# A change to a kernel

A Trainium2 kernel in raw Bass. Each change is traced through the code before it is run; then its result is given, and at the end why.

## The inputs

From the reference program:

~~~python
D_MODEL = 1024
BATCH = 1
SEQ = 1024
DEPTH = 1
CHUNK = 64
Q_BLOCK = 128
A_HEADS = 8
A_HEAD_DIM = 64
B_Q_HEADS = 16
B_KV_HEADS = 2
B_GROUP = B_Q_HEADS // B_KV_HEADS
B_HEAD_DIM = 64
WINDOW = 128
WINDOW_CHUNKS = WINDOW // CHUNK
NUM_BUCKETS = 32
MAX_DISTANCE = 128
TOTAL_HEADS = A_HEADS + B_Q_HEADS
D_FF = 4 * D_MODEL
DEEPNORM_ALPHA = (2 * DEPTH) ** 0.25
DEEPNORM_BETA = (8 * DEPTH) ** -0.25
LN_EPS = 1e-5
NEG_INF = -1e30
A_QK_WIDTH = A_HEADS * 2 * A_HEAD_DIM
A_V_WIDTH = A_HEADS * 2 * A_HEAD_DIM
B_Q_WIDTH = B_Q_HEADS * B_HEAD_DIM
B_KV_WIDTH = B_KV_HEADS * B_HEAD_DIM
IN_WIDTH = 2 * A_QK_WIDTH + A_V_WIDTH + B_Q_WIDTH + 2 * B_KV_WIDTH + 2 * D_MODEL
kernel_name = 'hybrid_diffattn_swa_sink_gated_deepnorm'
_drawn_inputs = setup_inputs
def setup_inputs(seed: int = 0) -> dict:
    key = jax.random.key(seed)
    ks = jax.random.split(key, 24)
    nrm = jax.random.normal
    f_in = D_MODEL ** -0.5
    col_scale = jnp.concatenate([
        jnp.ones((2 * A_QK_WIDTH,)), jnp.full((A_V_WIDTH,), DEEPNORM_BETA),
        jnp.ones((B_Q_WIDTH + B_KV_WIDTH,)), jnp.full((B_KV_WIDTH,), DEEPNORM_BETA),
        jnp.ones((2 * D_MODEL,))]) * f_in
    return {
        'x': nrm(ks[0], (BATCH, SEQ, D_MODEL)),
        'ln_in_g': 1.0 + 0.02 * nrm(ks[1], (D_MODEL,)),
        'ln_in_b': 0.02 * nrm(ks[2], (D_MODEL,)),
        'rel_bias': 0.5 * nrm(ks[3], (NUM_BUCKETS, TOTAL_HEADS)),
        'w_in': nrm(ks[4], (DEPTH, D_MODEL, IN_WIDTH)) * col_scale,
        'lambda_q1': 0.1 * nrm(ks[5], (DEPTH, A_HEAD_DIM)),
        'lambda_k1': 0.1 * nrm(ks[6], (DEPTH, A_HEAD_DIM)),
        'lambda_q2': 0.1 * nrm(ks[7], (DEPTH, A_HEAD_DIM)),
        'lambda_k2': 0.1 * nrm(ks[8], (DEPTH, A_HEAD_DIM)),
        'subln_g': 1.0 + 0.02 * nrm(ks[9], (DEPTH, 2 * A_HEAD_DIM)),
        'sinks': 0.5 * nrm(ks[10], (DEPTH, B_Q_HEADS)),
        'w_branch_a': nrm(ks[11], (DEPTH, A_V_WIDTH, D_MODEL)) * (DEEPNORM_BETA * A_V_WIDTH ** -0.5),
        'w_branch_b': nrm(ks[12], (DEPTH, B_Q_WIDTH, D_MODEL)) * (DEEPNORM_BETA * B_Q_WIDTH ** -0.5),
        'w_out': nrm(ks[13], (DEPTH, D_MODEL, D_MODEL)) * (DEEPNORM_BETA * f_in),
        'ln1_g': 1.0 + 0.02 * nrm(ks[14], (DEPTH, D_MODEL)),
        'ln1_b': 0.02 * nrm(ks[15], (DEPTH, D_MODEL)),
        'w_ff1': nrm(ks[16], (DEPTH, D_MODEL, D_FF)) * (DEEPNORM_BETA * f_in),
        'w_ff2': nrm(ks[17], (DEPTH, D_FF, D_MODEL)) * (DEEPNORM_BETA * D_FF ** -0.5),
        'ln2_g': 1.0 + 0.02 * nrm(ks[18], (DEPTH, D_MODEL)),
        'ln2_b': 0.02 * nrm(ks[19], (DEPTH, D_MODEL)),
    }
def setup_inputs(seed=0):
    import zlib
    import numpy as np
    out = dict(_drawn_inputs(seed))
    spreads = {}
    factors = {'lambda_q1': 200.0,
     'lambda_k1': 5.041,
     'lambda_q2': 7.362,
     'lambda_k2': 8.0,
     'subln_g': 26.971,
     'sinks': 200.0,
     'w_branch_b': 14.882,
     'ln1_g': 7.881,
     'ln1_b': 7.885,
     'ln2_g': 24.738,
     'ln2_b': 24.024}
    for name, (base, spread) in spreads.items():
        noise = np.random.default_rng([zlib.crc32(name.encode()), seed]).standard_normal(out[name].shape)
        drawn = base * np.exp(spread * noise) if base else spread * noise
        out[name] = __import__('jax').numpy.asarray(drawn.astype(out[name].dtype))
    for name, factor in factors.items():
        out[name] = (out[name] * factor).astype(out[name].dtype)
    return out
~~~

## The kernel

This version passes the check below. Parts that the changes do not touch are left out, as marked.

~~~python
import math
from contextlib import ExitStack
import numpy as np
import concourse.bass as bass
from concourse import mybir
F32 = mybir.dt.float32
F32R = mybir.dt.float32r
ALU = mybir.AluOpType
ACT = mybir.ActivationFunctionType
P = 128
SEQ = 1024
DM = 1024
KT = DM // P
NT = SEQ // P
HALF = 512
CHUNK = 64
# ... lines 17 to 19 left out
B_PAIRS = B_HEADS // 2
# ... lines 21 to 23 left out
ALPHA = 2.0 ** 0.25
# ... lines 25 to 27 left out
SCALE = HD ** -0.5
# ... lines 29 to 31 left out
TILES = ([(k, h) for h in range(A_HEADS) for k in ("qa", "ka", "va")]
         + [("kb", 0), ("vb", 0)] + [("qb", j) for j in range(B_PAIRS)]
         + [(kind, c) for kind in ("gb", "mb", "ga", "ma") for c in range(KT)]
         + [("ff", n) for n in range(2 * FF_STEPS)])
TILE = {t: n for n, t in enumerate(TILES)}
FF0 = TILE[("ff", 0)]
FREED_BY_ACT = ("va", "vb", "ga", "gb")
# ... lines 39 to 41 left out
B_STEPS = B_PAIRS // 2 * NT
FIRST = 3
ORDER = [(_n, _half) for _half in range(2) for _n in range(FIRST)]
for _n, (_kind, _i) in enumerate(TILES):
    if _n < FIRST:
        continue
    if _kind != "qb":
        ORDER += [(_n, 0), (_n, 1)]
    elif _i % 2 == 0:
        ORDER += [(_n, 0), (_n + 1, 0), (_n, 1), (_n + 1, 1)]
POS = {o: g for g, o in enumerate(ORDER)}
LAST = [max(POS[(_n, 0)], POS[(_n, 1)]) for _n in range(len(TILES))]
B_GROUP = POS[(TILE[("qb", 0)], 1)]
def freed(kind_by_act, group):
    return sum((TILES[ORDER[g][0]][0] in FREED_BY_ACT) == kind_by_act for g in range(group + 1))
def count_of(kinds, group):
    return sum(TILES[ORDER[g][0]][0] in kinds for g in range(group + 1))
MLP_FREED = freed(False, 2 * FF0 - 1)
BATCHES = []
for _h in range(A_HEADS):
    for _i in range(NT):
        if _i > 0:
            BATCHES += [("pa", _h, _i - 1, b) for b in range(1 + (_i - 1) // 4)]
        elif _h > 0:
            BATCHES += [("pa", _h - 1, NT - 1, b) for b in range(2)]
        if _i == 1:
            BATCHES += [("va", _h, b) for b in range(2)]
BATCHES += [("pa", A_HEADS - 1, NT - 1, b) for b in range(2)]
BATCHES += [("vb", 0, b) for b in range(2)]
BATCHES += [("pb", s, b) for s in range(B_STEPS) for b in range(2 if s % NT else 1)]
BATCHES += [(kind, t, b) for kind in ("ya", "h1") for t in range(NT) for b in range(2)]
BATCH = {b: n for n, b in enumerate(BATCHES)}
# ... lines 74 to 79 stand in the diff
FF_ORDER = [(0, 0), (0, 1), (1, 1), (1, 0)]
U_SLOT = [0, 2, 3, 5]
PRODUCTS, QUARTER = 7, 4
PER_STEP = PRODUCTS * QUARTER
RING0 = 2 * NT
# ... lines 85 to 87 left out
U_TAIL = {(n, half): b for b, (n, half) in zip((0, 1, 2, 3, 4, 5, 6, 11), [(n + t, half) for n in (0, 2) for t, half in FF_ORDER])}
W2_TAIL = [7, 12, 9, 14]
def program(nc, x, ln_in_g, ln_in_b, rel_bias, w_in, lambda_q1, lambda_k1, lambda_q2, lambda_k2, subln_g, sinks,
# ... lines 91 to 96 left out
    with ExitStack() as ctx:
# ... lines 98 to 113 left out
        ident = sb("ident", [P, P])
# ... lines 115 to 117 left out
        ROWS = (slice(0, HD), slice(HD, P))
# ... lines 119 to 121 left out
        w_third = [y[1][:, 4 + part, :].rearrange("p (t c) -> p t c", t=KT) for part in range(2)]
# ... lines 123 to 126 left out
        pT_b = [[t[:, slot, 0:768] for t in y] for slot in (3, 6)]
        q_b = [t[:, 0:2, :].rearrange("p h (j q) -> p h j q", j=2) for t in y]
        s_b = mix[:, 0:2, :].rearrange("p s k -> p (s k)")[:, 0:1568].rearrange("p (s c k) -> p s c k", s=2, c=4)
# ... lines 130 to 146 left out
        (u, w2), (u_full, w2_full) = (
            [[t[:, :, :].rearrange("p s k -> p (s k)")[:, at:at + PRODUCTS * HALF].rearrange("p (s q) -> p s q", s=PRODUCTS) for t in pair]
             for at in (0, PRODUCTS * HALF)] for pair in (y, y_full))
# ... lines 150 to 172 left out
        neg_mean = small[:, 248:252]
        sink_b, neg_sink = (small[:, 160 + 16 * n:176 + 16 * n].rearrange("p (g c) -> p g c", c=4) for n in range(2))
        mx4, neg_max4, sums4, inv4 = (small[:, 192 + 8 * n:200 + 8 * n].rearrange("p (s c) -> p s c", s=2) for n in range(4))
        sq_sum = small[:, 72:136].rearrange("p (t h) -> p t h", h=A_HEADS)
        std = small[:, 256:260]
# ... lines 178 to 183 stand in the diff
        table_loaded = sem("table_loaded")
        gb_loaded = sem("gb_loaded")
        gb_turned = sem("gb_turned")
        h_turned = sem("h_turned")
        h_hi = sem("h_hi")
# ... lines 189 to 208 left out
        tr_hi = sem("tr_hi")
        tr_lo = sem("tr_lo")
        scores_done = sem("scores_done")
        scores_read = sem("scores_read")
# ... lines 213 to 216 left out
        pb_scaled = sem("pb_scaled")
# ... lines 218 to 272 left out
        def w_tile(n, part):
            return w_third[part] if n == FIRST - 1 else w[part][:, n % 2]
# ... lines 275 to 279 left out
        def w_source(kind, n):
            cols = {"qa": Q_A, "ka": K_A, "va": V_A, "kb": K_B, "vb": V_B, "ga": G_A, "gb": G_B}
            if kind == "qb":
                src = w_in[0].rearrange("(t p) c -> p t c", p=P)
                return [(w_raw[:, :, g * HD:(g + 1) * HD],
                         src[:, :, Q_B + (n + 8 * g) * HD:Q_B + (n + 8 * g + 1) * HD]) for g in range(2)]
# ... lines 286 to 289 left out
            if kind in cols:
                src = w_in[0, :, cols[kind] + n * P:cols[kind] + (n + 1) * P]
            elif kind == "ma":
                src = w_branch_a[0, :, n * P:(n + 1) * P]
            else:
                src = w_ff1[0, :, n * P:(n + 1) * P]
            src = src.rearrange("(t p) c -> p t c", p=P)
            return [(w_raw[:, g * 4:g * 4 + 4, :], src[:, g * 4:g * 4 + 4, :]) for g in range(2)]
# ... lines 298 to 300 left out
        def probs_tiles(batch):
# ... lines 302 to 305 left out
            if kind == "pb":
# ... lines 307 to 309 left out
                return [(j, p_b[:, s % 2, HALF + j * P:HALF + (j + 1) * P]) for j in range(2)]
            if kind in ("ya", "h1"):
                _, t, b = batch
                return [(n, res[:, t, (4 * b + n) * P:(4 * b + n + 1) * P]) for n in range(4)]
            src = vT
# ... lines 315 to 321 stand in the diff
                return [(pT[i % 2][part][:, 4 * b:4 * b + c, :], bank[:, 0:c, :])]
# ... lines 323 to 329 stand in the diff
            if kind == "vb":
                tiles = slice(4 * batch[2], 4 * batch[2] + 4)
                return ([(v_main[part].rearrange("p t (g e) -> p t g e", e=HD)[:, tiles, 0:3:2, :], bank.rearrange("p t (g e) -> p t g e", g=2))]
                        + [(v_side[part][g * HD:(g + 1) * HD, tiles, g * HD:(g + 1) * HD], bank[CHUNK:P, :, g * HD:(g + 1) * HD]) for g in range(2)])
            _, t, b = batch
            dst = hT if kind == "h1" else y
            return [(dst[part][:, 4 * b:4 * b + 4, t * P:(t + 1) * P], bank[:, :, :])]
        @block.sync
        def _(sp):
            def load_weights(n):
                if n >= 1:
                    sp.wait_ge(w_lo_done, n)
                for dst, src in w_source(*TILES[n]):
                    sp.dma_start(dst, src).then_inc(raw_loaded, 16)
            def constants(signal, *pairs):
                for dst, src in pairs:
                    sp.dma_start(dst, src).then_inc(signal, 16)
# ... lines 347 to 349 left out
            for t in range(NT):
                sp.dma_start(res[:, t, :], x[0, t * P:(t + 1) * P, :]).then_inc(x_loaded[t], 16)
                if t == 1:
                    constants(gb_loaded, (ident[:, :], identity), (gb_rows[0:KT], by_tile(ln_in_g)), (gb_rows[KT:2 * KT], by_tile(ln_in_b)))
# ... lines 354 to 366 left out
            def skewed(head, first, n):
                return bass.AP(bias_rows.tensor, head * P * LINE + NEAR + first, [[LINE - 1, P], [1, n]])
            def load_bias_a(h):
                if h >= 2:
                    sp.wait_ge(scores_read, SCORE[("a", h - 1, 0, 0, 0)])
# ... lines 372 to 375 left out
            def load_bias_b(g):
# ... lines 377 to 380 left out
                if g >= 2:
                    sp.wait_ge(scores_read, SCORE[("b", g - 1, 0, 0, 0)])
# ... lines 383 to 385 left out
            for n in range(2, FF0):
# ... lines 387 to 422 left out
                if kind == "ma" and i == 0:
                    sp.wait_ge(scores_read, SCORE[("b", B_STEPS // NT - 1, NT - 1, 1, 0)] + 1)
# ... lines 425 to 444 left out
            def load_w2(s, row):
# ... lines 446 to 449 left out
                at = s * 2 + row
                src = ff2[:, bass.ds(at if isinstance(s, int) else sp.snap(at), 1), :]
                sp.dma_start(w2_full[:, 5 * row:5 * row + 2, :], src.rearrange("p n (h c) -> p (n h) c", h=2)).then_inc(w2_loaded[row], 16)
# ... lines 453 to 496 left out
        def _(pe):
            def three(bank, lhs, rhs, start, stop):
                pe.matmul(bank, lhs[0], rhs[0], start=start, stop=False)
                pe.matmul(bank, lhs[0], rhs[1], start=False, stop=False)
                return pe.matmul(bank, lhs[1], rhs[0], start=False, stop=stop)
            def group(n, half, kts=range(KT)):
                g = POS[(n, half)]
                if kts[0] == 0:
                    pe.wait_ge(w_lo_done, n + 1)
                    if g >= 2:
                        act = TILES[ORDER[g - 2][0]][0] in FREED_BY_ACT
                        pe.wait_ge(freed_act if act else freed_dve, freed(act, g - 2))
                right = y if TILES[n][0] in ("ma", "mb") else hT
                for t in kts:
                    mm = three(GEMM[g % 2][:, :], [w_tile(n, part)[:, t, :] for part in range(2)],
                               [a[:, t, half * HALF:(half + 1) * HALF] for a in right], t == 0, t == KT - 1)
                    if n == FF0 - 1 and half == 1 and t < KT - 1:
                        mm.then_inc(y_freed, 1)
                if kts[-1] == KT - 1:
                    mm.then_inc(gemm_done, 1)
# ... lines 517 to 534 stand in the diff
            pe.wait_ge(gb_loaded, 3 * 16)
            pe.transpose(PV[:, 0:2 * KT], gb_rows, ident[0:2 * KT, 0:2 * KT]).then_inc(gb_turned, 1)
            def turn_tokens(n):
                half, kt = n // KT, n % KT
                if n >= 4:
                    pe.wait_ge(h_full_done, n - 3)
                for t in range(4):
                    if kt == 0:
                        pe.wait_ge(ln_done, 4 * half + t + 1)
                    mm = pe.transpose(TURN[n % 4][:, t * P:(t + 1) * P], res[:, 4 * half + t, kt * P:(kt + 1) * P], ident[:, :])
                mm.then_inc(h_turned, 1)
# ... lines 546 to 548 left out
            pe.matmul(SC[0][0:A_HEADS + B_HEADS, 0:LINE], table, onehot, start=True, stop=True).then_inc(line_done, 1)
            for n in range(KT):
# ... lines 551 to 553 left out
                group(0, 0, [n])
            for kt in (0, 4):
                group(1, 0, range(kt, kt + 4))
                for n in range(2):
                    turn_tokens(KT + kt // 2 + n)
            for kt in range(0, KT, 2):
                group(2, 0, range(kt, kt + 2))
                turn_tokens(KT + 4 + kt // 2)
            for kt in range(KT):
                pe.wait_ge(*turned_lo(KT + kt))
                group(0, 1, [kt])
            for n in (1, 2):
                group(n, 1)
            pe.wait_ge(line_sb_done, 1)
            def attend_a(h, i):
                n = h * NT + i
                pe.wait_ge(tr_lo, max(BATCH[("pa", h, i, i // 4)], BATCH[("va", h, 1)]) + 1)
                if n:
                    pe.wait_ge(pv_read, n)
                for t in range(i + 1):
                    pe.matmul(PV[:, 0:2 * P], pT[i % 2][0][:, t, :], v_a[:, t, :, :], start=t == 0, stop=False)
                    mm = pe.matmul(PV[:, 0:P], pT[i % 2][1][:, t, :], v_a[:, t, 0, :], start=False, stop=t == i)
                mm.then_inc(pv_done, 1)
            for h in range(A_HEADS):
                at = 0
                for i in range(NT):
# ... lines 580 to 582 left out
                    def block_a(c, i=i):
                        keys = slice(c * HALF, min((c + 1) * HALF, (i + 1) * P))
                        for m in range(2):
                            unit = SCORE[("a", h, i, m, c)]
                            if unit >= 3:
                                pe.wait_ge(scores_read, unit - 2)
                            for part in range(2):
                                mm = pe.matmul(SC[unit % 3][:, 0:keys.stop - keys.start], q_a[h % 2][m][part][:, i * P:(i + 1) * P],
                                               k_a[h % 2][m][:, keys], start=part == 0, stop=part == 1)
                            mm.then_inc(scores_done, 1)
# ... lines 593 to 595 left out
                    for piece in range(HALVES[i]):
                        group(*ORDER[6 * (h + 1) + at // 2], range(at % 2 * 4, at % 2 * 4 + 4))
                        at += 1
                        if piece == 0:
# ... lines 600 to 605 left out
                                    pe.wait_ge(probs_ready, probs_count(step - 1) + b + 1)
                                    transposes(("pa", (step - 1) // NT, (step - 1) % NT, b))
                            if step >= 2:
                                attend_a((step - 2) // NT, (step - 2) % NT)
                            if i == 1:
# ... lines 611 to 618 stand in the diff
                if i % 4 == 0:
                    pe.wait_ge(freed_dve, freed(False, POS[(TILE[("qb", 2 * g + 1)], half)]))
# ... lines 621 to 629 stand in the diff
                pe.wait_ge(tr_lo, BATCH[("pb", s, 1 if i else 0)] + 1)
                if s == 0:
                    pe.wait_ge(v_zero, 2)
                    pe.wait_ge(pv_read, A_HEADS * NT)
                else:
                    pe.wait_ge(ob_read, s)
                values = [[t[:, i, 0:P] for t in v_main], [t[:, i, CHUNK:192] for t in v_main]]
                if i:
                    values.append([t[:, i - 1, :] for t in v_side])
                for n, v in enumerate(values):
# ... lines 640 to 647 stand in the diff
                    pe.wait_ge(probs_ready, probs_count(A_HEADS * NT))
                    for b in range(2):
                        transposes(("pa", A_HEADS - 1, NT - 1, b))
                    attend_a(A_HEADS - 1, NT - 2)
                    continue
                if s == 1:
                    group_b(1)
                    attend_a(A_HEADS - 1, NT - 1)
                    pe.wait_ge(freed_act, freed(True, LAST[TILE[("vb", 0)]]))
# ... lines 657 to 669 stand in the diff
                for c in range(KT):
                    if kind == "a":
                        pe.wait_ge(y_rows, c + 1)
                        for b in range(2):
                            transposes(("ya", c, b))
                    for half in range(2):
                        if kind == "a" or c >= 2:
                            group(TILE[("g" + kind, c)], half)
                if kind == "a":
                    pe.wait_ge(tr_lo, BATCH[("ya", NT - 1, 1)] + 1)
                else:
                    pe.wait_ge(yb_lo, KT)
                for c in range(KT):
                    for half in range(2):
                        group(TILE[("m" + kind, c)], half)
            for at, n in enumerate(WO_ORDER):
                pe.wait_ge(merged_lo, 2 * n + 2)
                pe.wait_ge(*wo_split(n))
                for g in range(4):
                    t, half = g // 2, g % 2
                    mm = three(RING[g][:, :], [a[:, n, t * P:(t + 1) * P] for a in hT],
                               [a[:, n, half * HALF:(half + 1) * HALF] for a in y], at == 0, at == KT - 1)
                    if at == KT - 1:
                        mm.then_inc(ring_done, 1)
# ... lines 694 to 698 left out
            for t in range(2, NT):
                for half in range(2):
                    pe.wait_ge(ring_read, ring - 3)
                    for n in range(KT):
                        mm = three(RING[ring % 4][:, :], [a[:, n, t * P:(t + 1) * P] for a in hT],
                                   [a[:, n, half * HALF:(half + 1) * HALF] for a in y], n == 0, n == KT - 1)
                    mm.then_inc(ring_done, 1)
# ... lines 706 to 709 left out
            def hidden(s, k, kts=range(KT)):
                n, half = FF_ORDER[k]
                if kts[0] == 0:
# ... lines 713 to 716 left out
                for t in kts:
                    mm = three(GEMM[k % 2][:, :], [a[:, n, t, :] for a in w],
                               [a[:, t, half * HALF:(half + 1) * HALF] for a in hT], t == 0, t == KT - 1)
                if kts[-1] == KT - 1:
                    mm.then_inc(gemm_done, 1)
# ... lines 722 to 732 left out
            def last_result():
                pe.wait_ge(w2_lo, FAST * PRODUCTS + 8)
                for g in range(2 * NT):
# ... lines 736 to 739 left out
                    for n in range(4):
                        mm = three(RING8[g % 6][:, :], [a[:, U_TAIL[n, t // 4], t % 4 * P:(t % 4 + 1) * P] for a in y_block],
                                   [a[:, W2_TAIL[n] + half, :] for a in y_block], n == 0, n == 3)
                    mm.then_inc(ring_done, 1)
            pe.wait_ge(tr_lo, BATCH[("h1", 3, 1)] + 1)
# ... lines 745 to 747 left out
            pe.wait_ge(tr_lo, BATCH[("h1", NT - 1, 1)] + 1)
            for piece in range(1, 4):
                hidden(0, piece)
            result(0)
            with pe.Fori(1, FAST) as s:
                for piece in range(4):
                    hidden(s, piece)
                result(s)
            for s in (FAST, FAST + 1):
                for piece in range(4):
                    hidden(s, piece)
            last_result()
        @block.scalar
        def _(act):
# ... lines 762 to 770 left out
            def batch_hi(batch, scale=1.0):
                act.wait_ge(tr_done, BATCH[batch] + 1)
                for dst, src in batch_views(batch, 0):
                    ins = act.activation(dst, src, ACT.Copy, scale=scale)
                ins.then_inc(tr_hi, 1)
            def group_hi(n, half):
# ... lines 777 to 780 left out
                src = GEMM[g % 2][:, :]
                if kind == "qa":
                    for m in range(2):
                        ins = act.activation(q_a[h % 2][m][0][ROWS[m], cols], src[ROWS[m]], ACT.Copy, scale=SCALE)
                    ins.then_inc(qk_hi, 1)
                elif kind == "ka":
                    for m in range(2):
                        ins = act.activation(k_a[h % 2][m][ROWS[m], cols], src[ROWS[m]], ACT.Copy)
                    ins.then_inc(qk_hi, 1)
                elif kind == "qb":
                    act.activation(q_b[0][:, half, h % 2, :], src, ACT.Copy, scale=SCALE).then_inc(qk_hi, 1)
                elif kind == "kb":
                    act.activation(k_b[0][:, cols], src, ACT.Copy).then_inc(qk_hi, 1)
                elif kind in ("va", "vb"):
                    act.activation(vT[:, cols], src, ACT.Copy).then_inc(freed_act, 1)
                else:
                    act.activation(res[:, h, cols], src, ACT.Sigmoid).then_inc(freed_act, 1)
            def double_queries(h):
                act.wait_ge(qk_hi, count_of(("qa", "ka", "kb", "qb"), POS[(TILE[("qa", h)], 1)]))
                for m in range(2):
                    hi = q_a[h % 2][m][0]
                    ins = act.activation(hi[ROWS[1 - m]], hi[ROWS[m]].bitcast(F32), ACT.Copy)
                ins.then_inc(q_doubled, 1)
# ... lines 804 to 828 left out
            for n in range(KT):
# ... lines 830 to 833 left out
                if n == 3:
                    act.wait_ge(line_done, 1)
                    act.activation(line_sb, SC[0][0:A_HEADS + B_HEADS, 0:LINE], ACT.Copy).then_inc(line_sb_done, 1)
# ... lines 837 to 878 left out
            for h in range(A_HEADS):
                at = 0
                for i in range(NT):
# ... lines 882 to 884 left out
                    for piece in range(HALVES[i]):
                        done = ORDER[6 * (h + 1) + at // 2] if at % 2 else None
                        if done and i != 1:
                            group_hi(*done)
                        at += 1
                        if piece == 0:
# ... lines 891 to 906 left out
            def yb_high(c, rows_read):
                act.wait_ge(scores_done, SCORE[("b", rows_read // NT, rows_read % NT, 1, 0)] + 1)
                act.wait_ge(ob_read, (c // 2 + 1) * NT)
                act.activation(y[0][:, c, :], res[:, c, :], ACT.Copy).then_inc(yb_hi, 1)
            def gate_raw(n, half):
                act.wait_ge(gemm_done, POS[(n, half)] + 1)
                act.activation(res[:, TILES[n][1], half * HALF:(half + 1) * HALF], GEMM[POS[(n, half)] % 2][:, :], ACT.Copy).then_inc(freed_act, 1)
            def o_rows_b(s):
# ... lines 915 to 925 stand in the diff
                    e = act.activation(s_b[:, slot, c, first:193], s_b[:, slot, c, first:193], ACT.Exp,
                                       bias=neg_max4[:, slot, c:c + 1], accum_out=sums4[:, slot, c:c + 1])
                e.then_inc(exp_done, 1)
                if s == 0:
# ... lines 930 to 935 stand in the diff
                    act.wait_ge(side_zero, 2)
                    for b in range(2):
                        batch_hi(("vb", 0, b))
                    out_rows(A_HEADS * NT - 1, A_HEADS - 1, NT - 1)
                    store_rows(A_HEADS * NT - 1)
# ... lines 941 to 949 stand in the diff
                if s == B_STEPS - 4:
# ... lines 951 to 957 stand in the diff
            o_rows_b(B_STEPS - 1)
            gate_raw(TILE[("gb", 1)], 1)
            def out_hi(n):
                act.wait_ge(wo_loaded[n], 16)
                if n < KT - 1:
# ... lines 963 to 966 left out
            for kind in ("b", "a"):
                for c in range(KT):
# ... lines 969 to 971 left out
                    elif c >= 2:
                        act.wait_ge(ob_read, B_STEPS)
# ... lines 974 to 979 left out
                    if kind == "a":
                        act.wait_ge(tr_lo, BATCH[("ya", c, 1)] + 1)
# ... lines 982 to 1046 left out
            def u_tail_high(piece):
                b = U_TAIL[piece // 4 * 2 + FF_ORDER[piece % 4][0], FF_ORDER[piece % 4][1]]
                hidden_cut(FAST, piece, y_block_full[1][:, b, :])
                act.wait_ge(freed_dve, MLP_FREED + 4 * FAST + piece + 1)
# ... lines 1051 to 1062 left out
            for piece in (5, 6, 7):
                u_tail_high(piece)
# ... lines 1065 to 1067 left out
        def _(pool):
            splits = [0]
            def split_weights(upto):
                while splits[0] <= min(upto, len(TILES) - 1):
                    n = splits[0]
                    pool.wait_ge(w_hi_done, n + 1)
                    for at in range(0, KT, 2):
                        ins = pool.tensor_tensor(w_tile(n, 1)[:, at:at + 2], w_raw[:, at:at + 2, :], w_tile(n, 0)[:, at:at + 2].bitcast(F32), ALU.subtract)
                    ins.then_inc(w_lo_done, 1)
# ... lines 1077 to 1087 left out
            for n in [*range(KT - 1), *range(KT, 2 * KT)]:
                kt, cols = n % KT, slice(n // KT * HALF, (n // KT + 1) * HALF)
                pool.wait_ge(h_hi, n + 1)
                for at in range(0, HALF, HALF // 2):
                    half_cols = slice(cols.start + at, cols.start + at + HALF // 2)
                    ins = pool.tensor_tensor(hT[1][:, kt, half_cols], h_full[:, n % 4, at:at + HALF // 2], hT[0][:, kt, half_cols].bitcast(F32), ALU.subtract)
                ins.then_inc(h_lo, 1)
# ... lines 1095 to 1098 left out
            for n in range(FIRST, TILE[("qb", 1)] + 1):
                if n == TILE[("vb", 0)]:
# ... lines 1101 to 1105 left out
            def set_sink(s):
                pool.tensor_copy(s_b[:, s % 2, :, 192:193], sink_b[:, s // NT, :].unsqueeze(2)).then_inc(sink_set, 1)
            pool.wait_ge(tr_done, BATCH[("pa", A_HEADS - 1, NT - 2, 1)] + 1)
            set_sink(0)
            set_sink(1)
            for s in range(B_STEPS):
                slot = s % 2
                pool.wait_ge(inv_ready, A_HEADS * NT + s + 1)
                if s == 0:
                    pool.wait_ge(tr_done, BATCH[("pa", A_HEADS - 1, NT - 1, 1)] + 1)
                if s >= 2:
                    pool.wait_ge(tr_done, BATCH[("pb", s - 2, 1 if (s - 2) % NT else 0)] + 1)
                if s % NT:
                    pool.tensor_tensor(p_b[:, slot, HALF:768].rearrange("p (c k) -> p c k", c=4), s_b[:, slot, :, 0:CHUNK],
                                       inv4[:, slot, :].unsqueeze(2).broadcast_to([P, 4, CHUNK]), ALU.mult)
                pool.tensor_tensor(p_b[:, slot, 0:HALF].rearrange("p (c k) -> p c k", c=4), s_b[:, slot, :, CHUNK:192],
                                   inv4[:, slot, :].unsqueeze(2).broadcast_to([P, 4, P]), ALU.mult).then_inc(pb_scaled, 1)
                if s == 0:
                    pool.wait_ge(pv_done, A_HEADS * NT)
                    for part in range(2):
                        pool.memset(v_main[part][:, :, HD:P].bitcast(F32), 0.0).then_inc(v_zero, 1)
                if s + 2 < B_STEPS:
# ... lines 1128 to 1132 left out
            for n in WO_POOL:
                pool.wait_ge(wo_hi, WO_ORDER.index(n) + 1)
                for at in range(0, DM, HALF):
                    ins = pool.tensor_tensor(y[1][:, n, at:at + HALF], mix[:, n % 4, at:at + HALF], y[0][:, n, at:at + HALF].bitcast(F32), ALU.subtract)
                ins.then_inc(wo_lo[0], 1)
            pool.wait_ge(ln_in_scaled, 2)
            for t in range(ROWS_DVE, NT):
                pool.wait_ge(res_loaded[t], 16)
                for at in range(0, DM, HALF):
                    ins = pool.tensor_tensor(res[:, t, at:at + HALF], res[:, t, at:at + HALF], ln_in[0][:, at:at + HALF], ALU.mult)
                ins.then_inc(h_gained[1], 1)
                pool.wait_ge(h_gained[1], t - ROWS_DVE + 1)
                for at in range(0, DM, HALF):
                    ins = pool.tensor_tensor(res[:, t, at:at + HALF], res[:, t, at:at + HALF], ln_in[1][:, at:at + HALF], ALU.add)
                ins.then_inc(h_rows[1], 1)
# ... lines 1148 to 1175 left out
            def u_tail_low(piece):
                tail_low(u_hi, piece, U_TAIL[piece // 4 * 2 + FF_ORDER[piece % 4][0], FF_ORDER[piece % 4][1]], u_lo)
# ... lines 1178 to 1188 left out
            for piece in (5, 6, 7):
                u_tail_low(piece)
        @block.vector
        def _(dve):
            ticks = [0]
            def link(ins):
                ticks[0] += 1
                ins.then_inc(dve_chain, 1)
                dve.wait_ge(dve_chain, ticks[0])
            def batch_lo(batch, scale=None):
                dve.wait_ge(tr_hi, BATCH[batch] + 1)
                for (dst, src), (hi, _) in zip(batch_views(batch, 1), batch_views(batch, 0)):
                    if scale is None:
                        ins = dve.tensor_tensor(dst, src, hi.bitcast(F32), ALU.subtract)
                    else:
                        ins = dve.scalar_tensor_tensor(dst, src, scale, hi.bitcast(F32), ALU.mult, ALU.subtract)
                ins.then_inc(tr_lo, 1)
            def qk_lo(n, half):
                kind, h = TILES[n]
                g = POS[(n, half)]
                dve.wait_ge(qk_hi, count_of(("qa", "ka", "kb", "qb"), g))
                cols = slice(half * HALF, (half + 1) * HALF)
                bank = GEMM[g % 2]
                if kind == "qb":
                    pieces = [[t[:, half, h % 2, :] for t in q_b] + [bank[:, :]]]
                elif kind == "kb":
                    pieces = [[t[:, cols] for t in k_b] + [bank[:, :]]]
                elif kind == "qa":
                    dve.wait_ge(q_zero, 2 * (h % 2 + 1))
                    pieces = [[t[ROWS[m], cols] for t in q_a[h % 2][m]] + [bank[ROWS[m], :]] for m in range(2)]
                else:
                    pieces = [[k_a[h % 2][m][rows, cols] for rows in (ROWS[m], ROWS[1 - m])] + [bank[ROWS[m], :]] for m in range(2)]
                for hi, lo, src in pieces:
                    ins = dve.scalar_tensor_tensor(lo, src, 1.0 if kind in ("ka", "kb") else SCALE, hi.bitcast(F32), ALU.mult, ALU.subtract)
                ins.then_inc(freed_dve, 1)
            def moments(n, t):
                s = n % 4
                for half in range(2):
                    ins = dve.bn_stats(stats[:, 6 * half:6 * half + 6], res[:, t, half * HALF:(half + 1) * HALF])
                link(ins)
# ... lines 1229 to 1249 left out
            def finish_row(n, t, src, shift):
# ... lines 1251 to 1254 left out
                dve.scalar_tensor_tensor(res[:, t, :], src, rstd[:, s:s + 1], shift, ALU.mult, ALU.add).then_inc(ln_done, 1)
            def row_and_sum(t, half, bank):
                cols = slice(half * HALF, (half + 1) * HALF)
                dve.tensor_tensor_reduce(out=res[:, t, cols], in0=res[:, t, cols], in1=bank, scale=1.0, scalar=0.0,
# ... lines 1259 to 1285 left out
            qk_lo(0, 0)
            for n in range(KT, 2 * KT):
# ... lines 1288 to 1290 left out
                if n == KT + 3:
                    qk_lo(1, 0)
            dve.wait_ge(const_loaded, 6 * 16)
            for m in range(2):
                ins = dve.tensor_tensor(lam_rows[:, 2 * m, :], lam_rows[:, 2 * m, :], lam_rows[:, 2 * m + 1, :], ALU.mult)
            link(ins)
            for m in range(2):
                ins = dve.reduce_sum(lam_e[:, m:m + 1], lam_rows[:, 2 * m, :], mybir.AxisListType.X)
            ins.then_inc(lam_dve, 1)
# ... lines 1300 to 1305 left out
            for n in range(2):
                qk_lo(n, 1)
# ... lines 1308 to 1327 left out
            for h in range(A_HEADS):
                at = 0
                dve.wait_ge(bias_ready, h + 1)
                link(dve.memset(bias_a[0:CHUNK, h % 2, SEQ - CHUNK:SEQ], MASKED))
                for i in range(NT):
# ... lines 1333 to 1335 left out
                    if step >= 2:
                        pi = (h, i - 2) if i >= 2 else (h - 1, NT + i - 2)
                        dve.wait_ge(tr_done, BATCH[("pa",) + pi + (pi[1] // 4,)] + 1)
                    for c in range(chunks):
                        for m in range(2):
                            lo, hi = c * HALF, min((c + 1) * HALF, (i + 1) * P)
                            n = SCORE[("a", h, i, m, c)]
                            dve.wait_ge(scores_done, n + 1)
                            off = (NT - 1 - i) * P
                            dve.tensor_tensor_reduce(out=s_a[:, slot, m, lo:hi], in0=SC[n % 3][:, 0:hi - lo],
                                                     in1=bias_a[:, h % 2, off + lo:off + hi], scale=1.0, scalar=MASKED,
                                                     op0=ALU.add, op1=ALU.max, accum_out=mx[:, slot, m, c:c + 1]).then_inc(scores_read, 1)
                        if c == 0 and i > 4:
                            combine(step - 1)
                        if c == 0 and late is not None:
                            qk_lo(*late)
                            late = None
                    dve.wait_ge(scores_read, SCORE[("a", h, i, 1, chunks - 1)] + 1)
# ... lines 1354 to 1358 left out
                    for piece in range(HALVES[i]):
                        if at % 2 and TILES[ORDER[6 * (h + 1) + at // 2][0]][0] not in FREED_BY_ACT:
                            if piece or i == 1:
                                late = ORDER[6 * (h + 1) + at // 2]
                            else:
                                qk_lo(*ORDER[6 * (h + 1) + at // 2])
                        at += 1
                        if piece:
# ... lines 1367 to 1371 left out
                            combine(step)
                        if step >= 2:
                            sum_halves(step - 2)
                        if i == 1:
                            for b in range(2):
# ... lines 1377 to 1384 stand in the diff
                dve.tensor_tensor(y[1][:, c, :], res[:, c, :], y[0][:, c, :].bitcast(F32), ALU.subtract).then_inc(yb_lo, 1)
            for s in range(B_STEPS):
                g, i, slot = s // NT, s % NT, s % 2
                first = 0 if i else CHUNK
                if i == 0:
                    dve.wait_ge(bias_b_loaded[g % 2], 64 * (g // 2 + 1))
                    dve.memset(bias_b[g % 2][0:CHUNK, :, :, 2 * CHUNK:192], MASKED)
                    link(dve.memset(bias_b[g % 2][CHUNK:P, :, :, 0:CHUNK], MASKED))
                if s >= 2:
                    dve.wait_ge(pb_scaled, s - 1)
                for m in range(2):
                    n = SCORE[("b", g, i, m, 0)]
# ... lines 1397 to 1403 stand in the diff
                dve.wait_ge(scores_read, SCORE[("b", g, i, 1, 0)] + 1)
                dve.scalar_tensor_tensor(neg_max4[:, slot, :], mx4[:, slot, :], -1.0, neg_sink[:, g, :], ALU.mult, ALU.min).then_inc(max_ready, 1)
                if s == 0:
                    dve.memset(v_side[1].bitcast(F32), 0.0).then_inc(side_zero, 1)
                    combine(A_HEADS * NT - 1)
# ... lines 1409 to 1428 stand in the diff
                dve.wait_ge(gemm_done, g + 1)
                dve.tensor_tensor(dst[:, c % 4 if dst is mix else c, cols], GEMM[g % 2][:, :], res[:, c, cols], ALU.mult).then_inc(freed_dve, 1)
            def merged_low(n):
                c, cols = n // 2, slice(n % 2 * HALF, (n % 2 + 1) * HALF)
                dve.wait_ge(merged_hi, n + 1)
                dve.tensor_tensor(hT[1][:, c, cols], res[:, c, cols], hT[0][:, c, cols].bitcast(F32), ALU.subtract).then_inc(merged_lo, 1)
            def over_norms(c):
                dve.wait_ge(o_loaded[c], 16)
                for h in range(A_HEADS):
                    z = res[:, c, h * P:(h + 1) * P]
                    ins = dve.tensor_scalar(z, z, sq_sum[:, c, h:h + 1], None, ALU.mult)
                ins.then_inc(y_rows, 1)
# ... lines 1441 to 1518 left out
            def dve_step(s):
# ... lines 1520 to 1543 left out
                for j in range(PER_STEP):
                    i, total = j // QUARTER, sums_of[j // QUARTER][j % QUARTER]
                    dve.wait_ge(ring_done, s * PER_STEP + (RING0 + j + 1))
                    bank = RING8[j % 8][:, :]
                    if not isinstance(s, int):
                        ins = dve.tensor_tensor(total, total, bank, ALU.add)
                    elif i in (0, 1, 4):
                        ins = dve.tensor_copy(total, bank)
                    else:
                        ins = dve.scalar_tensor_tensor(total, total, ALPHA, bank, ALU.mult, ALU.add)
                    ins.then_inc(ring_read, 1)
# ... lines 1555 to 1559 left out
            def tail_block(piece):
                hidden_block(FAST, piece, y_block_full[1][:, U_TAIL[piece // 4 * 2 + FF_ORDER[piece % 4][0], FF_ORDER[piece % 4][1]], :])
            p6, p7 = ([mix[:, at + n, :].rearrange("p (t c) -> p t c", t=2) for n in range(2)] for at in (0, 2))
            left, right, low_left, low_right = ([res[:, at + 2 * n:at + 2 * n + 2, cols] for n in range(2)]
                                                for at in (0, 4) for cols in (slice(0, HALF), slice(HALF, DM)))
# ... lines 1565 to 1568 left out
            for n in range(2):
                fold(left[n], first_sum[n]).then_inc(folded, 1)
# ... lines 1571 to 1588 left out
            for piece in (6, 7):
                tail_block(piece)
# ... lines 1591 to 1629 left out
~~~

## The check

Each version is built for the chip and then run in the instruction-level simulator with its race detector on. The run must end, and the outputs must be finite and agree with the reference within bounds. A version can fail by a data race, a semaphore race, a deadlock, NaN or inf, wrong values, a read of memory that it has not written, or a refusal by the build. The simulator fills memory that was never written with NaN and refuses most reads of bytes that still belong to an earlier tile. The race detector takes semaphore waits and drains, with what follows from them, as order. Queue order serves between TensorE's matmuls and transposes, except in the row-tile case below; on another engine it does not order a compute instruction's write after an earlier compute instruction's read, whatever the distance. It also counts as data races, when nothing orders them, two engines on one PSUM bank and 32-partition quadrant, reads included; two matmuls from different row tiles of one tiling mode into one bank and quadrant; and two Pool instructions in which different Q7 cores both read or both write the same 16 partitions, the cores being counted from each operand's start partition. A wait on an engine's compute instruction covers its earlier compute instructions. Most reads of SBUF or PSUM bytes last written under another tensor's name are refused, padding included.

## Change 1, to the kernel above

~~~diff
--- before.py
+++ after.py
@@ -74,6 +74,9 @@
 SCORES = [("a", h, i, m, c) for h in range(A_HEADS) for i in range(NT) for c in range(1 + i // 4) for m in range(2)]
 SCORES += [("b", s // NT, s % NT, m, 0) for s in range(B_STEPS) for m in range(2)]
 SCORE = {s: n for n, s in enumerate(SCORES)}
+PAIRED = SCORE[("b", 0, 2, 0, 0)]
+def tr_bank(n):
+    return 0 if BATCH[("pb", 0, 0)] <= n <= BATCH[("pb", B_STEPS - 1, 1)] else n % 2
 def probs_count(n):
     return sum(1 + m % NT // 4 for m in range(n))
 HALVES = [1, 1, 2, 2, 1, 2, 2, 1]
@@ -178,6 +181,9 @@
         banks = [ctx.enter_context(nc.psum_tensor(f"bank{i}", [P, HALF], F32)) for i in range(8)]
         GEMM, SC, TR, PV = banks[0:2], banks[2:5], banks[5:7], banks[7]
         TURN = TR + SC[1:3]
+        SC_PAIRED = SC + TR[1:2]
+        def score_bank(unit):
+            return SC_PAIRED[(unit - PAIRED) % 4] if unit >= PAIRED else SC[unit % 3]
         RING = [banks[2], banks[3], banks[4], banks[7]]
         RING8 = RING + [banks[5], banks[6], banks[0], banks[1]]
         ln_in_loaded = sem("ln_in_loaded")
@@ -315,7 +321,7 @@
             return [(n, src[:, (4 * batch[2] + n) * P:(4 * batch[2] + n + 1) * P]) for n in range(4)]
         def batch_views(batch, part):
             kind, n = batch[0], BATCH[batch]
-            bank = TR[n % 2][:, :].rearrange("p (n q) -> p n q", q=P)
+            bank = TR[tr_bank(n)][:, :].rearrange("p (n q) -> p n q", q=P)
             if kind == "pa":
                 _, h, i, b = batch
                 c = min(4, i + 1 - 4 * b)
@@ -323,7 +329,7 @@
             if kind == "pb":
                 _, s, b = batch
                 width = 512 if b == 0 else 256
-                return [(pT_b[s % 2][part][:, 512 * b:512 * b + width], TR[n % 2][:, 0:width])]
+                return [(pT_b[s % 2][part][:, 512 * b:512 * b + width], TR[tr_bank(n)][:, 0:width])]
             if kind == "va":
                 b = batch[2]
                 return [(v_a[:, 4 * b:4 * b + 4, part, :], bank[:, :, :])]
@@ -517,18 +523,17 @@
             def transposes(batch):
                 n = BATCH[batch]
                 if n >= 2:
-                    pe.wait_ge(tr_lo, n - 1)
+                    pe.wait_ge(tr_lo, n if tr_bank(n) == tr_bank(n - 1) else n - 1)
                 for at, src in probs_tiles(batch):
-                    mm = pe.transpose(TR[n % 2][:, at * P:(at + 1) * P], src, ident[:, :])
+                    mm = pe.transpose(TR[tr_bank(n)][:, at * P:(at + 1) * P], src, ident[:, :])
                 mm.then_inc(tr_done, 1)
             def scores(units, pieces):
-                if units[1] >= 3:
-                    pe.wait_ge(scores_read, units[1] - 2)
+                pe.wait_ge(scores_read, (units[0] - PAIRED) // 4 * 4 + PAIRED if units[0] >= PAIRED else units[1] - 2)
                 for queries, keys, at in pieces:
                     for left, right in ((0, 0), (0, 1), (1, 0)):
                         for m in range(2):
                             rows = slice(m * HD, (m + 1) * HD)
-                            mm = pe.matmul(SC[units[m] % 3][:, at:at + keys.stop - keys.start], queries[left][rows],
+                            mm = pe.matmul(score_bank(units[m])[:, at:at + keys.stop - keys.start], queries[left][rows],
                                            k_b[right][rows, keys], start=not (left or right), stop=left == 1)
                             if left == 1 and at == pieces[-1][2]:
                                 mm.then_inc(scores_done, 1)
@@ -611,8 +616,8 @@
                                 pe.wait_ge(freed_act, freed(True, LAST[TILE[("va", h)]]))
                                 for b in range(2):
                                     transposes(("va", h, b))
-            def group_b(piece):
-                group(*ORDER[B_GROUP + piece // 2], range(piece % 2 * 4, piece % 2 * 4 + 4))
+            def group_b(piece, kts=range(4)):
+                group(*ORDER[B_GROUP + piece // 2], range(piece % 2 * 4 + kts[0], piece % 2 * 4 + kts[-1] + 1))
             def scores_b(s):
                 g, i = s // NT, s % NT
                 half, at = i // 4, i % 4 * P
@@ -621,9 +626,10 @@
                 scores([SCORE[("b", g, i, m, 0)] for m in range(2)],
                        [([t[:, half, j, at:at + P] for t in q_b], slice(i * P - CHUNK if i else 0, (i + 1) * P), j * 192 + (0 if i else CHUNK))
                         for j in range(2)])
-            def transposes_b(s):
-                pe.wait_ge(pb_scaled, s + 1)
-                for b in range(2 if s % NT else 1):
+            def transposes_b(s, b):
+                if b == 0:
+                    pe.wait_ge(pb_scaled, s + 1)
+                if b == 0 or s % NT:
                     transposes(("pb", s, b))
             def attend_b(s):
                 i = s % NT
@@ -640,8 +646,11 @@
                     mm = three(PV[:, 0:2 * P], v, [t[:, n * 2 * P:(n + 1) * 2 * P] for t in pT_b[s % 2]], n == 0, n == len(values) - 1)
                 mm.then_inc(pv_done, 1)
             for s in range(B_STEPS):
-                if s != 1:
+                if s == 0:
+                    scores_b(0)
+                elif s % 2 == 0:
                     scores_b(s)
+                    scores_b(s + 1)
                 if s == 0:
                     group_b(0)
                     scores_b(1)
@@ -657,13 +666,17 @@
                     for b in range(2):
                         transposes(("vb", 0, b))
                 if s < B_STEPS - 1:
-                    group_b(s + 1)
-                transposes_b(s - 1)
+                    group_b(s + 1, range(2))
+                transposes_b(s - 1, 0)
+                if s < B_STEPS - 1:
+                    group_b(s + 1, range(2, 4))
                 if s >= 2:
                     attend_b(s - 2)
+                transposes_b(s - 1, 1)
             group(TILE[("gb", 1)], 0)
-            transposes_b(B_STEPS - 1)
+            transposes_b(B_STEPS - 1, 0)
             attend_b(B_STEPS - 2)
+            transposes_b(B_STEPS - 1, 1)
             group(TILE[("gb", 1)], 1)
             attend_b(B_STEPS - 1)
             for kind in ("b", "a"):
@@ -915,11 +928,13 @@
                 g, i = s // NT, s % NT
                 act.wait_ge(pv_done, A_HEADS * NT + s + 1)
                 act.activation(res[:, 2 * g:2 * g + 2, i * P:(i + 1) * P], PV[:, 0:2 * P].rearrange("p (j q) -> p j q", j=2), ACT.Copy).then_inc(ob_read, 1)
-            def probs_hi(s):
-                for b in range(2 if s % NT else 1):
+            def probs_hi(s, b):
+                if b == 0 or s % NT:
                     batch_hi(("pb", s, b))
             for s in range(B_STEPS):
                 slot, first = s % 2, 0 if s % NT else CHUNK
+                if s % 2 and s > 1:
+                    probs_hi(s - 1, 0)
                 act.wait_ge(max_ready, A_HEADS * NT + s + 1)
                 act.wait_ge(sink_set, s + 1)
                 for c in range(4):
@@ -930,6 +945,8 @@
                     for b in range(2):
                         batch_hi(("pa", A_HEADS - 1, NT - 1, b))
                     out_rows(A_HEADS * NT - 2, A_HEADS - 1, NT - 2)
+                if s % 2 == 0 and s:
+                    probs_hi(s - 1, 0)
                 if s == 1 or s % 2 == 0 and 2 <= s < B_STEPS - 4:
                     group_hi(*ORDER[B_GROUP + s // 2])
                 if s == 1:
@@ -941,9 +958,10 @@
                 if s >= B_STEPS - 2:
                     act.wait_ge(yb_lo, 1)
                     gate_raw(TILE[("gb", 0)], s - (B_STEPS - 2))
-                if s >= 1:
-                    probs_hi(s - 1)
+                if s == 1:
+                    probs_hi(0, 0)
                 if s >= 2:
+                    probs_hi(s - 1, 1)
                     o_rows_b(s - 2)
                 if s % NT in (1, 3):
                     split_weights(TILE[("qb", 0)] + s // NT * 2 + s % NT // 2 + 2)
@@ -951,7 +969,8 @@
                     yb_high(0, B_STEPS - 5)
             yb_high(1, B_STEPS - 1)
             split_weights(TILE[("gb", 2)])
-            probs_hi(B_STEPS - 1)
+            for b in range(2):
+                probs_hi(B_STEPS - 1, b)
             o_rows_b(B_STEPS - 2)
             act.wait_ge(yb_lo, 2)
             gate_raw(TILE[("gb", 1)], 0)
@@ -1377,8 +1396,8 @@
                                 batch_lo(("va", h, b))
                             qk_lo(*late)
                             late = None
-            def probs_lo(s):
-                for b in range(2 if s % NT else 1):
+            def probs_lo(s, b):
+                if b == 0 or s % NT:
                     batch_lo(("pb", s, b))
             def yb_low(c):
                 dve.wait_ge(yb_hi, c + 1)
@@ -1397,7 +1416,7 @@
                     dve.wait_ge(scores_done, n + 1)
                     for j in range(2):
                         c = 2 * j + m
-                        ins = dve.tensor_tensor_reduce(out=s_b[:, slot, c, first:192], in0=SC[n % 3][:, j * 192 + first:(j + 1) * 192],
+                        ins = dve.tensor_tensor_reduce(out=s_b[:, slot, c, first:192], in0=score_bank(n)[:, j * 192 + first:(j + 1) * 192],
                                                        in1=bias_b[g % 2][:, j, m, first:], scale=1.0, scalar=MASKED,
                                                        op0=ALU.add, op1=ALU.max, accum_out=mx4[:, slot, c:c + 1])
                     ins.then_inc(scores_read, 1)
@@ -1409,20 +1428,29 @@
                     for b in range(2):
                         batch_lo(("pa", A_HEADS - 1, NT - 1, b))
                     sum_halves(A_HEADS * NT - 2)
-                if s == 1 or s % 2 == 0 and 2 <= s < B_STEPS - 4:
-                    qk_lo(*ORDER[B_GROUP + s // 2])
+                if s == 1:
+                    qk_lo(*ORDER[B_GROUP])
+                elif s % 2:
+                    probs_lo(s - 1, 0)
                 dve.wait_ge(exp_done, A_HEADS * NT + s + 1)
                 dve.reciprocal(inv4[:, slot, :], sums4[:, slot, :]).then_inc(inv_ready, 1)
+                if s % 2 == 0 and s:
+                    probs_lo(s - 1, 0)
+                    if s < B_STEPS - 4:
+                        qk_lo(*ORDER[B_GROUP + s // 2])
                 if s == 1:
                     sum_halves(A_HEADS * NT - 1)
                     for b in range(2):
                         batch_lo(("vb", 0, b))
-                if s >= 1:
-                    probs_lo(s - 1)
+                if s == 1:
+                    probs_lo(0, 0)
+                if s >= 2:
+                    probs_lo(s - 1, 1)
                 if s == B_STEPS - 3:
                     yb_low(0)
             yb_low(1)
-            probs_lo(B_STEPS - 1)
+            for b in range(2):
+                probs_lo(B_STEPS - 1, b)
             def gated(kind, c, half, dst):
                 g = POS[(TILE[(kind, c)], half)]
                 cols = slice(half * HALF, (half + 1) * HALF)
~~~

### Trace

1. Hunks in order.
 - `PAIRED` and `tr_bank(n)`: transposes of the "pb" batches all go to `TR[0]`; others keep `n % 2`.
 - `SC_PAIRED`, `score_bank`: from unit `PAIRED`, scores rotate over `SC[0..2]` and `TR[1]`.
 - `batch_views` (twice) and `transposes`: bank by `tr_bank`; the wait is `tr_lo >= n` if the previous batch has the same bank, else `n - 1`.
 - `scores`: new `scores_read` wait, new bank.
 - `group_b`, `transposes_b(s, b)`, PE loop and tail: GEMM pieces halved, transposes interleaved, scores issued in pairs at even s.
 - ACT: `probs_hi(s, b)` split and moved.
 - DVE: `probs_lo(s, b)` split and moved, `qk_lo` moved after `reciprocal` at even s, `score_bank(n)` as `in0`.

2. Numbers. Scores of branch a: 4*2 + 4*4 = 24 per head, 192 in all, so step s of b has units 192+2s and 193+2s. `PAIRED` = 196. `B_STEPS` = 32. Batches: head 0 has 10 "pa" + 2 "va" = 12, heads 1 to 7 have 14 each, giving 110. The last "pa" are 110, 111; "vb" are 112, 113; pb(0,0) = 114, pb(1,0) = 115, pb(1,1) = 116. Eight steps give 15 batches, so pb ends at 173 and "ya" starts at 174. `tr_bank(112)` = 0, `tr_bank(113)` = 1, `tr_bank(114..173)` = 0, `tr_bank(174)` = 0, `tr_bank(175)` = 1.

3. Score rotation. s=2: units 196, 197 in `SC[0]`, `SC[1]`, wait 196. s=3: units 198, 199 in `SC[2]`, `TR[1]`, wait (2//4)*4+196 = 196. s=4: 200, 201 in `SC[0]`, `SC[1]`, wait 200. s=5: 202, 203, wait 200. s=31: units 254, 255, (58//4)*4+196 = 252. Each pair of steps waits for all reads of the preceding pair, so score against score is safe. At s=2 the older units 192 to 195 sit in SC0, SC1, SC2, SC0, all read at 196. Within a step, m=0 and m=1 are different row tiles but go to different banks. That closes.

4. Transposes inside the pb range. n=115 waits `tr_lo >= 115`, meaning batch 114 has been read; the same holds up to 173. n=174 has the bank of 173 and waits 174. n=175 goes to `TR[1]` and waits 174; step 31's read of `TR[1]` precedes `probs_lo(31, b)` on DVE, and tr_lo 174 covers it. The exit is safe.

5. Entry into the shared bank: who last used `TR[1]` before unit 199? Batch 113, ("vb",0,1), was transposed into it. ACT reads it in `batch_hi(("vb", 0, b))`, DVE in `batch_lo(("vb", 0, b))`, whose completion raises tr_lo to 114. Is PE held until tr_lo reaches 114 before `scores_b(3)`?
 PE at s=1: `group_b(1)`, `attend_a`, `pe.wait_ge(freed_act, ...)`, transposes 112 and 113, `group_b(2, range(2))`, `transposes_b(0, 0)`, `group_b(2, range(2, 4))`, and `transposes_b(0, 1)`, which issues nothing since 0 % NT is 0. At s=2: `scores_b(2)`, `scores_b(3)`.
 - Batch 114 waits `n if tr_bank(n) == tr_bank(n - 1) else n - 1`; the banks are 0 and 1, so the wait is 113. This covers batch 112 only. It also waits `pb_scaled >= 1`.
 - `group_b(2, range(2))` is ORDER[55], waiting `w_lo_done` for a weight tile the Pool loop to `TILE[("qb", 1)]` splits, and `freed_dve` for ORDER[53], done by DVE in head 7.
 - `group_b(2, range(2, 4))` has kts[0] = 2, hence no wait.
 - `scores_b(2)` and `scores_b(3)`: `i % 4 == 0` is false, so only `scores_read >= 196`.

6. Does any of those waits imply the vb reads by another path? DVE at s=1 increments `scores_read` to 196 in its score loop; only afterwards come `qk_lo(*ORDER[B_GROUP])`, `reciprocal`, `sum_halves(A_HEADS * NT - 1)` and the two vb `batch_lo`. So 196 says nothing of batch 113. `pb_scaled >= 1` comes from Pool step 0, which needs `inv_ready` of step 0 and `tr_done` of 112 at most, and nothing of vb. tr_lo at 113 comes from the DVE instruction for batch 112, immediately before that for 113. It implies ACT's hi of batch 112 (tr_hi 113), not of 113. The first wait that would cover batch 113 is `tr_lo >= 115` for batch 115, and `transposes_b(1, 0)` stands after `scores_b(3)`. Therefore the PE write of unit 199 into `TR[1]` is unordered with the ACT and the DVE read of batch 113. PE's own transposes of 113 precede the write in queue order, but the readers are on other engines. The Trainium skill's PSUM page says two engines on one bank and quadrant at once collide, and that the bank must be guarded by semaphores. PE has 12 GEMM matmuls, four transposes and some scores between, so elapsed time may be favourable, but time is not an order.

7. Deadlock check, since it could come first. At s=2, ACT does exp 2, then `probs_hi(1, 0)`; PE issues `transposes_b(1, 0)` after `pb_scaled >= 2` and `tr_lo >= 115`, both from step 1. DVE gives inv 2 after exp 2, then `probs_lo(1, 0)`, then `qk_lo` of ORDER[55], whose GEMM PE finishes after `transposes_b(1, 0)`. Batch (1,1) follows `attend_b(0)`, which needs tr_lo 115. At s=3, ACT's `probs_hi(2, 0)` precedes exp 3; PE's transpose needs `pb_scaled >= 3`, hence inv 2, already given, and `tr_lo >= 117`, given at DVE's end of s=2. No cycle. s=4 waits 200, which DVE gives in s=3 before any dependence on PE's s=4.

8. Group handoffs. s=8 needs ORDER[57] freed: `qk_lo` at s=6. s=12 needs 59: at s=10. Queries of half 0 are rewritten at ACT s=4 after `max_ready` for step 4, so scores 0 to 3 are finished. Last: group 68 (gb0) ends at s=28 and 69 at s=30; `gate_raw` at s=30, 31 finds them. Group 70 waits 68's release at s=30. No hang.

9. `pT_b` slots: hi of pb(s-1,0) overwrites what `attend_b(s-3)` read; PE issues that attend one iteration before the transpose whose `tr_done` ACT awaits, so it is covered. `p_b` is guarded by Pool's `tr_done` for the last batch of s-2. Operands are legal: DVE reads one PSUM tensor, `TR[1]` holds 384 of 512 columns.

10. Weighing. The pair scheme is sound in the steady state and at its exit. At its entry the old user of `TR[1]`, batch 113, is never awaited before unit 199. No printed wait orders the two, on any schedule, and no hang comes before. The forecast is a race on PSUM bank `TR[1]` at `scores_b(3)`, between TensorE's write and the vb reads on ScalarE and VectorE.

Verdict before the run: it fails with a data race (chance of passing: 6 in 100).

### Result

The version failed with a data race.

~~~text
PsumBankConflict: PSUM bank conflict (core 0): PE WRITE(bank6) and the earlier DVE READ(bank6) both use PSUM bank 6, partitions 0-31, and nothing orders them: the earlier instruction is DVE instruction #1061 and engine PE is only synchronized with DVE instructions through #1060.
Prior Instruction I-13407 : DVE TensorTensor wait:S[tr_hi]>=114 out=[dt.float32r@y_lo_set+4864:[[8192, 128], [192, 4], [128, 2], [1, 64]]] in=[dt.float32@bank6_set:[[512, 128], [1, 512]], dt.float32@y_hi_set+4864:[[8192, 128], [192, 4], [128, 2], [1, 64]]] op=AluOpType.subtract 
Current Instruction I-4001 :  PE Matmult out=[dt.float32@bank6_set:[[512, 128], [1, 192]]] in=[dt.float32r@y_hi_set+526656:[[8192, 64], [1, 192]], dt.float32r@y_hi_set+524672:[[8192, 64], [1, 128]]] start_tensor_calc=True stop_tensor_calc=False tile_size=(64, 128) tile_position=(64, 0) 
~~~

## Trying a fix

Steps 5 and 6 of the trace found this. `bank6` is `TR[1]`; the prior DVE subtraction, waiting `tr_hi` >= 114, is the lo read of batch 113, ("vb", 0, 1), and the PE matmul is unit 199 of `scores_b(3)`. PE must await `tr_lo` >= 114 there.

~~~diff
--- before.py
+++ after.py
@@ -651,4 +651,6 @@
                 elif s % 2 == 0:
                     scores_b(s)
+                    if s == 2:
+                        pe.wait_ge(tr_lo, BATCH[("vb", 0, 1)] + 1)
                     scores_b(s + 1)
                 if s == 0:
~~~

`tr_lo` reaches 114 only when DVE's last read of batch 113 completes, itself after ACT's `tr_hi` 114, so both readers of `TR[1]` precede unit 199. DVE and ACT reach it in s=1 with work PE has already issued, so no cycle appears. Later `tr_lo` increments follow the counted ones. The later entries to `TR[1]` are held by `scores_read`, and the exit by `tr_lo` 174. What remains is a fault in the moved calls that this one hid. Chance of passing: 87 in 100.

The patched version passed the check.

The run confirms the added wait: nothing in the check objects to `scores_b(3)` any more, though the patched version was not run on a chip. It cures the fault, since `tr_lo` at 114 stands behind the DVE read and, through `tr_hi`, the ACT read. It gives up the overlap with those reads of `scores_b(3)` and of the `group_b(3, range(2))` matmuls behind it in PE's queue; `scores_b(2)` stays free of the wait. No hunk was tested alone.

## Why change 1 failed

The rule is one bank and quadrant, two engines, nothing ordering them. It stands in the check's text and on the Trainium skill's PSUM page, which says that an actual overlap raises `PSUM_COLLISION` and corrupts reads.

In the kernel before the change, scores kept to `SC[unit % 3]`, and the bank was next written by batch 115, behind `tr_lo` >= 114.

On a chip an overlap can give wrong data. Not run there.

The trace in hindsight. The forecast before the first run was right. Steps 5 and 6 decided it, and their waits and bank numbers hold. Recounted: vb are 112 and 113, pb is 114 to 173, `PAIRED` is 196, the twelve GEMM matmuls hold. The first result settles the DVE half of the fault. The ACT read in step 6 is a second pair that the message does not name; the patched version orders it too. Its pass also settles, for the simulator, the doubts closed in steps 3, 4, 7, 8 and 9. The count of four transposes for batch 114 leans on partly left-out `probs_tiles` lines, and the verdict does not need it.

To carry over. When a rotation takes over a PSUM bank from another use, find the last access of each engine under the old use and check that waits order it before the first new access by another engine, since steady-state waits may cover only the new users.
